# A change to a kernel

A Trainium2 kernel in raw Bass. Each change is traced through the code before it is run; then its result is given, and at the end why.

## The inputs

From the reference program:

~~~python
D_MODEL = 1024
BATCH = 1
SEQ = 256
DEPTH = 2
N_HEADS = 16
HEAD_DIM = D_MODEL // N_HEADS
ATTN_W = N_HEADS * HEAD_DIM
DIL_PAIRS = ((128, 1), (512, 4), (2048, 16))
N_DIL = len(DIL_PAIRS)
BLOCK = 128
KV_RANK = 256
N_IDX_HEADS = 8
IDX_DIM = 64
TOPK_MAX = 256
N_MEM = 256
N_CROSS_HEADS = 4
CROSS_HEAD_DIM = 64
CROSS_WIDTH = N_CROSS_HEADS * CROSS_HEAD_DIM
REL_BUCKETS = 32
REL_MAX_DIST = 2048
D_FF_DENSE = 2816
N_EXPERTS = 8
TOP_K_EXPERTS = 2
D_FF_EXPERT = 3584
RMS_EPS = 1e-6
NEG_INF = -1e30
A_IN = N_DIL * ATTN_W + 2 * ATTN_W + CROSS_WIDTH
B_IN = ATTN_W + KV_RANK + N_IDX_HEADS * IDX_DIM + IDX_DIM + N_IDX_HEADS + CROSS_WIDTH
OUT_IN = ATTN_W + CROSS_WIDTH
N_EVEN = (DEPTH + 1) // 2
N_ODD = DEPTH // 2
kernel_name = "hybrid_dilated_dsa_moe_decoder"
_drawn_inputs = setup_inputs
def setup_inputs(seed: int = 0) -> dict:
    key = jax.random.key(seed)
    ks = iter(jax.random.split(key, 32))
    nrm = lambda shape, fan_in: jax.random.normal(next(ks), shape, jnp.float32) * (fan_in ** -0.5)
    gain = lambda shape: 1.0 + 0.02 * jax.random.normal(next(ks), shape, jnp.float32)
    D = D_MODEL
    return {
        "x": jax.random.normal(next(ks), (BATCH, SEQ, D), jnp.float32),
        "mem": jax.random.normal(next(ks), (BATCH, N_MEM, D), jnp.float32),
        "rel_bias": 0.2 * jax.random.normal(next(ks), (REL_BUCKETS, N_HEADS), jnp.float32),
        "mem_norm": gain((D,)),
        "final_norm": gain((D,)),
        "mixer_norm": gain((DEPTH, D)),
        "ffn_norm": gain((DEPTH, D)),
        "w_mem_kv": nrm((DEPTH, D, 2 * CROSS_WIDTH), D),
        "w_out": nrm((DEPTH, OUT_IN, D), OUT_IN),
        "even_w_in": nrm((N_EVEN, D, A_IN), D),
        "even_w_gate": nrm((N_EVEN, D, D_FF_DENSE), D),
        "even_w_up": nrm((N_EVEN, D, D_FF_DENSE), D),
        "even_w_down": nrm((N_EVEN, D_FF_DENSE, D), D_FF_DENSE),
        "odd_w_in": nrm((N_ODD, D, B_IN), D),
        "odd_kv_norm": gain((N_ODD, KV_RANK)),
        "odd_w_uk": nrm((N_ODD, KV_RANK, N_HEADS, HEAD_DIM), KV_RANK),
        "odd_w_uv": nrm((N_ODD, KV_RANK, N_HEADS, HEAD_DIM), KV_RANK),
        "odd_w_router": nrm((N_ODD, D, N_EXPERTS), D),
        "odd_w_gate": nrm((N_ODD, N_EXPERTS, D, D_FF_EXPERT), D),
        "odd_w_up": nrm((N_ODD, N_EXPERTS, D, D_FF_EXPERT), D),
        "odd_w_down": nrm((N_ODD, N_EXPERTS, D_FF_EXPERT, D), D_FF_EXPERT),
    }
def setup_inputs(seed=0):
    import zlib
    import numpy as np
    out = dict(_drawn_inputs(seed))
    spreads = {}
    factors = {'mem_norm': 4.842, 'final_norm': 2.879, 'odd_kv_norm': 3.261}
    for name, (base, spread) in spreads.items():
        noise = np.random.default_rng([zlib.crc32(name.encode()), seed]).standard_normal(out[name].shape)
        drawn = base * np.exp(spread * noise) if base else spread * noise
        out[name] = __import__('jax').numpy.asarray(drawn.astype(out[name].dtype))
    for name, factor in factors.items():
        out[name] = (out[name] * factor).astype(out[name].dtype)
    return out
~~~

## The kernel

This version passes the check below. Parts that the changes do not touch are left out, as marked.

~~~python
import math
from contextlib import ExitStack
import numpy as np
import concourse.bass as bass
from concourse import mybir
F32 = mybir.dt.float32
F32R = mybir.dt.float32r
I32 = mybir.dt.int32
U32 = mybir.dt.uint32
ALU = mybir.AluOpType
ACT = mybir.ActivationFunctionType
P = 128
D = 1024
DC = D // P
SEQ = 256
TT = SEQ // P
HEADS, HD = 16, 64
PAIRS = HEADS // 2
XPAIRS = 2
NPAIR = PAIRS + XPAIRS
# ... lines 21 to 24 left out
NBR = 3
# ... lines 26 to 33 left out
EXPERTS = 8
# ... lines 35 to 38 left out
CAP = 128
EXTRA = 2 * SEQ // (CAP + 1)
NPASS = EXPERTS + EXTRA
COLS = NPASS + 1
RING = 7
UNIT = 1024
HALF = 2 * UNIT
SLOTS = 6
LATE = PAIRS - 1
NARROW = DC * EXPERTS
COPIES = 32
CAUSAL = P + SEQ
C_ID, C_MASK, C_TRI, C_ONES, C_IOTA, C_HOT = 0, 128, 1152, 1280, 1408, 1540
C_TOK, C_ROW = 1536, 1538
C_N = C_HOT + 384
G_MEM, G_MIX0, G_FFN0, G_MIX1, G_FFN1, G_KV, G_N = 0, 8, 16, 24, 32, 40, 42
# ... lines 55 to 60 left out
def shape_constants():
    c = np.zeros((P, C_N), np.float32)
    row, col = np.arange(P)[:, None], np.arange(P)[None, :]
# ... lines 64 to 83 left out
ORDER = [(kind, j, q) for kind, j in STAGES for q in range(stage_units(kind, j))]
PASS_UNITS = len(ORDER)
# ... lines 86 to 99 left out
IDX_KEY, IDX_Q, IDX_W, IDX_C = 0, 1, 5, 6
# ... lines 101 to 106 left out
class Units:
    def __init__(self):
        self.slot, self.previous, self.loads, self.at = [], [], [], {}
        last, loaded = [None] * SLOTS, [0] * SLOTS
        def add(key, slot, loads=1):
# ... lines 112 to 119 left out
        for l in range(2):
# ... lines 121 to 123 left out
            for key in late_units(l):
                if key[0] == "pair":
                    add(key, (5, 0)[key[2] - PAIRS] if l == 0 else (5, 4)[key[2] - PAIRS])
                else:
                    add(key, (key[2] + 1) % SLOTS)
            if l == 0:
                for n in range(len(FFN)):
                    add(("ffn", n), n % SLOTS)
                for n in range(8):
                    add(("idx", n), n % SLOTS, 2 if n == IDX_KEY else 1)
        add(("router", 0), SLOTS - 1)
        self.count = len(self.slot)
U = Units()
BASE = U.count
assert all(U.slot[BASE - SLOTS + u] == u for u in range(SLOTS)) and PASS_UNITS % SLOTS == 0
def along(i, first, values):
    if isinstance(i, int):
        return values[i - first]
    step = values[1] - values[0]
    assert all(b - a == step for a, b in zip(values, values[1:]))
    return i * step + (values[0] - first * step)
class Pair:
# ... lines 146 to 162 left out
    def bank(self, m):
# ... lines 164 to 169 left out
    last = PAIRS // 2 - 3
# ... lines 171 to 179 left out
def build(nc, x, mem, rel_bias, gains, final_norm, consts, w_mem_kv, w_out, even_w_in, even_w_gate,
# ... lines 181 to 200 left out
    Q_X = (NBR + 2) * D
# ... lines 202 to 204 left out
    O_X = O_WI + IDX_HEADS
    with ExitStack() as ctx:
        def sb(name, shape, dt=F32):
            return ctx.enter_context(nc.sbuf_tensor(name, shape, dt))
        def sem(name):
            return ctx.enter_context(nc.semaphore(name))
        ps = ctx.enter_context(nc.psum_tensor("ps", [P, 8, 512], F32))
        big = sb("big", [P, RING * HALF])
        raw = [big[:, s * UNIT:(s + 1) * UNIT] for s in range(SLOTS)]
# ... lines 214 to 218 left out
        X = sb("X", [P, TT, D])
        XH = sb("XH", [P, TT, D])
        h_two = sb("h_two", [P, DC, 2, SEQ], F32R)
        h_hi, h_lo = h_two[:, :, 0, :], h_two[:, :, 1, :]
        m_hi = sb("m_hi", [P, NPAIR, SEQ], F32R)
        m_lo = sb("m_lo", [P, NPAIR, SEQ], F32R)
        con = sb("con", [P, C_N])
        gn = sb("gn", [P, G_N])
        relb = sb("relb", [BUCKETS, HEADS])
        z = sb("z", [P, NBR * CAUSAL])
        pr = sb("pr", [P, NBR * CAUSAL])
        tmp = sb("tmp", [P, CAUSAL])
        pn = sb("pn", [P, 512])
# ... lines 232 to 238 left out
        small = sb("small", [P, 64])
# ... lines 240 to 245 left out
        rt = selm
        itab = sb("itab", [P, 5], I32)
        uidx = sb("uidx", [P, TT, 8], U32)
        row_next = sb("row_next", [P, 1], I32)
        row_now = sb("row_now", [P, 1], I32)
        nar = vT[0:8, :]
        ebuf = qT[0:HEADS, :, :, :].rearrange("h r b n -> h (r b n)")[:, 0:384]
        ident = con[:, C_ID:C_ID + P]
        tri = con[:, C_TRI:C_TRI + P]
        ones = con[:, C_ONES:C_ONES + P]
        iota = con[:, C_IOTA:C_IOTA + P]
        iota8 = con[:, C_IOTA:C_IOTA + 8]
        causal = con[:, C_MASK + 768:C_MASK + 1024]
        ss, ms, sd, rstd = (small[:, i:i + 2] for i in (0, 2, 4, 6))
# ... lines 260 to 272 left out
        esg, eh = qT[:, :, :, :].rearrange("p r b n -> p (r b n)")[:, 0:WIDE], pr[:, 0:WIDE]
        e_all = h_two[:, :, :, :].rearrange("p c s n -> p (c s n)").rearrange("p (s r k n) -> p s r k n", s=2, r=2, k=WIDE // P)
        e_hi, e_lo = e_all[:, 0, :, :, :], e_all[:, 1, :, :, :]
        g_hi = m_hi[:, 0:4, :].rearrange("p c n -> p (c n)").rearrange("p (c n) -> p c n", c=DC)
        g_lo = m_lo[:, 0:4, :].rearrange("p c n -> p (c n)").rearrange("p (c n) -> p c n", c=DC)
# ... lines 278 to 287 stand in the diff
        assert COLS <= 12
        slotc = rt[:, 128:152].rearrange("p (t k) -> p t k", t=2)
        gatec = rt[:, 152:176].rearrange("p (t k) -> p t k", t=2)
        dlt, ex2, den2, g1, g2 = (rt[:, i:i + 2] for i in (176, 178, 180, 182, 184))
        qss = small[:, 16:20].rearrange("p (t k) -> p t k", t=TT)
        fma, fms, fsd, frs = (small[:, i:i + 2] for i in (20, 22, 24, 26))
        over, pa, pb, pc = (rt[:, i:i + 8] for i in (192, 200, 208, 216))
        ind = rt[:, 224:248].rearrange("p (k e) -> p k e", k=EXTRA)
        tabf = rt[:, 256:260]
        known = rt[:, 260:264].rearrange("p (t k) -> p t k", t=2)
        gate_next, gate_now = rt[:, 264:265], rt[:, 265:266]
        tok256, row256 = con[:, C_TOK:C_TOK + 2], con[:, C_ROW:C_ROW + 1]
        s_con, s_rel, s_idn, s_gns, s_one = map(sem, ("consts_in", "rel_in", "ident_in", "gains_in", "one_ready"))
        s_x, s_mem = ([sem(f"{n}{t}_in") for t in range(TT)] for n in ("x", "mem"))
        s_e, s_eb, s_scrw, s_bias, s_bm = map(sem, ("rel_rows", "rel_rows_sb", "rows_out", "bias_in", "bias_masked"))
        s_ss, s_ms, s_sd, s_rstd, s_xh, s_ntr, s_nhi, s_nlo = map(
            sem, ("sum_squares", "mean_square", "root", "rstd", "normalised", "norm_turned", "norm_hi", "norm_lo"))
        s_nma = sem("mean_square_part")
        s_gs, s_us, s_gc, s_uc = map(sem, ("gate_summed", "up_summed", "gate_half_copied", "up_half_copied"))
        s_xrow, s_diag, s_rb, s_rbe, s_gr = map(
            sem, ("routed_rows", "rstd_diagonal", "rstd_spread", "rstd_spread_sb", "gate_scaled"))
        s_xr, s_row0 = map(sem, ("residual_added", "row_quarter_complete"))
        s_raw = [sem(f"raw_in{s}") for s in range(SLOTS)]
        s_hi, s_lo, s_used = map(sem, ("unit_hi", "unit_lo", "unit_used"))
        names = ("evacuated", "turned_v", "values", "scores", "scores_read", "masked", "max", "exp",
                 "added", "summed", "third_left", "third_read", "probs", "probs_turned", "probsT", "mixed", "mix_hi", "mix_lo", "dve_rden")
        s_at = [{n: sem(f"{n}{l}") for n in names} for l in range(2)]
        s_me = sem("mem_evacuated")
        s_plo = sem("unit_lo_by_pool")
        s_fs, s_fh, s_fhi, s_fa = map(sem, ("ffn_silu", "ffn_hidden", "ffn_hidden_hi", "ffn_hidden_lo"))
        s_wi, s_qie, s_wie = map(sem, ("idx_weights_turned", "idx_qk_sb", "idx_weights_sb"))
# ... lines 319 to 327 stand in the diff
        s_im, s_idx, s_saved, s_rows, s_put, s_xback, s_now = map(
            sem, ("index_summed", "index_ready", "rows_saved", "rows_fetched", "rows_added", "x_back", "row_now_set"))
        s_silu, s_h, s_ht, s_ehi, s_elo, s_y, s_cmb, s_xadd = map(
            sem, ("silu_done", "hidden", "hidden_turned", "hidden_hi", "hidden_lo", "y_out", "combined", "x_added"))
        s_fin, s_out, s_fgin = map(sem, ("final", "stored", "final_gain_in"))
        s_yt, s_qss, s_fma, s_fms, s_fsd, s_frs, s_fg = map(
            sem, ("last_y_half", "quarter_squares", "final_mean_part", "final_mean", "final_root", "final_rstd",
                  "gained"))
        NORM_MEM, NORM_MIX0, NORM_FFN0, NORM_MIX1, NORM_FFN1, NORM_END = range(6)
        GCOL = (G_MEM, G_MIX0, G_FFN0, G_MIX1, G_FFN1)
        QT = 2 * TT
        PLAIN = (NORM_FFN0, NORM_FFN1)
        XH_AT = {NORM_MEM: 0, NORM_MIX0: QT, NORM_MIX1: 2 * QT}
        XR = {NORM_MIX0: 0, NORM_FFN0: QT, NORM_MIX1: 2 * QT, NORM_FFN1: 3 * QT}
# ... lines 342 to 372 left out
        def norm_bank(c):
            return ps[:, (0, 1, 5, 6)[c % 4], 0:SEQ]
        def mem_bank(l, values):
# ... lines 376 to 381 stand in the diff
            return ps[:, 6:8, :].rearrange("p k n -> p (k n)")[:, 0:FTS[j]]
        def width(pair, m):
            return RC * P if pair.kind == "odd" and m > 0 else UNIT
# ... lines 385 to 394 left out
        def _(sp):
            def load(i, first, units, src, n=UNIT):
# ... lines 397 to 399 left out
                slot = U.slot[units[0]]
                dst = raw[slot][:, 0:n].rearrange("p (c n) -> p c n", c=src.shape[1])
                sp.dma_start(dst, src).then_inc(s_raw[slot], 16)
            def mat(pair, m):
                l, g = pair.l, pair.g
                if pair.cross:
                    col = (Q_X, O_X)[l] + (g - PAIRS) * P
# ... lines 407 to 472 left out
            def half_free(i, before):
                sp.wait_ge(s_lo, before + 2 * (i - RING) + 2)
            load(0, 0, [U.at[("router", 0)]], w_router, NARROW)
            sp.wait_ge(s_at[1]["scores_read"], 2 * PAIRS + 1)
            for i in range(4):
                half_load(i, 0)
            sp.wait_ge(s_lo, BASE)
            for i in range(4, RING):
                half_load(i, 0)
            for i in range(RING, HALVES):
                half_free(i, BASE)
                half_load(i, 0)
            sp.wait_ge(s_at[1]["mixed"], 2 * NPAIR + 1)
            sp.dma_start(fin_gain, bass.AP(final_norm.tensor, 0, [[0, P], [1, D]])).then_inc(s_fgin, 16)
            with sp.Fori(1, EXPERTS) as p:
# ... lines 488 to 494 stand in the diff
                with sp.If(n_pass > EXPERTS + k):
                    for i in range(HALVES):
                        half_free(i, PASS_UNITS * (EXPERTS + k) + BASE)
                        half_load(i, e)
            sp.wait_ge(s_added, n_pass + 1)
            sp.dma_start(X[:, :, :], sum_rows[0:SEQ, :].rearrange("(t p) d -> p t d", p=P)).then_inc(s_xback, 16)
            for t in range(TT):
                sp.wait_ge(s_fin, 2 * t + 2)
                sp.dma_start(out_d[:, t, :], XH[:, t, :]).then_inc(s_out, 16)
            sp.wait_ge(s_out, 16 * TT)
        @block.gpsimd
        def _(pool):
            pool.dma_start(gn[:, :], gains).then_inc(s_gns, 16)
            pool.dma_start(con[0:BUCKETS, C_HOT:C_N], consts[0:BUCKETS, C_HOT:C_N]).then_inc(s_rel, 16)
# ... lines 509 to 538 left out
            for g in range(2):
                for m in range(3):
                    u = U.at[("pair", 1, g, m)]
                    slot, n = U.slot[u], width(pair_at(1, g), m)
                    pool.wait_ge(s_hi, u + 1)
                    nc.gpsimd.tensor_tensor(w_lo[:, slot, 0:n], raw[slot][:, 0:n], w_hi[:, slot, 0:n].bitcast(F32),
                                            ALU.subtract).then_inc(s_plo, 1)
            def save(rows, tile, count):
                pool.dma_start(rows[0:SEQ, :].rearrange("(t p) d -> p t d", p=P), tile[:, :, :]).then_inc(s_saved, 16)
# ... lines 548 to 553 stand in the diff
            pool.sem_inc(s_added, 1)
            pool.wait_ge(s_tab, 1)
            n_pass = pool.value_load(itab[0:1, 0:1], min_val=EXPERTS, max_val=NPASS)
            with pool.Fori(0, n_pass) as p:
                pool.wait_ge(s_y, p + 1)
                pool.wait_ge(s_now, p + 1)
                pool.sem_inc(s_turn, 1)
# ... lines 561 to 563 left out
                pool.sem_inc(s_added, 1)
                pool.wait_ge(s_idx, p + 2)
                pool.sem_inc(s_turn, 1)
# ... lines 567 to 572 left out
        def _(pe):
            mm, tr = nc.tensor.matmul, nc.tensor.transpose
# ... lines 575 to 578 left out
            def split(i, first, units, c, n=UNIT):
                pe.wait_ge(s_lo, along(i, first, [u + 1 for u in units]))
                slot = U.slot[units[0]]
# ... lines 582 to 586 left out
            def tok(t):
                return slice(t * P, (t + 1) * P)
            def keep_warm(n, bank):
                two = h_two[:, 0, :, :].rearrange("p s n -> p (s n)")
                for _ in range(n):
                    mm(ps[:, bank, :], h_hi[:, 0, 0:P], two, start=True, stop=True)
            def norm_turn(k, chunks=range(4)):
                for c in chunks:
                    if DC * k + c >= 4:
                        pe.wait_ge(s_nlo, DC * k + c - 3)
                    if c % (DC // 2) == 0:
                        if k in PLAIN:
                            pe.wait_ge(s_xr, XR[k] - 1 + c // (DC // 2))
                        else:
                            pe.wait_ge(s_xh, XH_AT[k] + TT + TT * (c // (DC // 2)))
                    for t in range(TT):
                        last = tr(norm_bank(c)[:, tok(t)], (X if k in PLAIN else XH)[:, t, c * P:(c + 1) * P], ident)
                    last.then_inc(s_ntr, 1)
# ... lines 605 to 770 left out
            def ffn_unit(i, first, ns, start=False, stop=False, norm=None):
# ... lines 772 to 787 left out
                bank = (4 if kind == "gate" else 6) + par
                for k in range(DC):
# ... lines 790 to 793 left out
                    last = mm(ps[:, bank, 0:SEQ], w[1][:, k, :], h_hi[:, k, :], start=False, stop=k == DC - 1,
                              skip_group_check=True)
# ... lines 796 to 814 left out
            def narrow(u, sb_count):
                product(ps[0:8, 7, 0:SEQ], split(0, 0, [u], DC, NARROW), HS, DC, NORM_FFN1 if sb_count == 2 else None)
                yield
                pe.wait_ge(s_nar, sb_count)
                for t in range(TT):
                    last = tr(ps[:, 7, 256 + t * 8:256 + (t + 1) * 8], nar[:, tok(t)], ident[0:8, 0:8])
                yield last
# ... lines 822 to 824 left out
            turning = narrow(U.at[("idx", IDX_W)], 1)
# ... lines 826 to 833 left out
            for h in range(IDX_HEADS):
# ... lines 835 to 841 left out
                mm(ps[:, h % 2, P:CAUSAL], qiT[r, h // 2, P:SEQ], kiT[r, :], start=True, stop=True).then_inc(s_isc, 1)
            latent(0)
            latent(1)
            def turn_latent():
                keep_warm(8, 4)
                pe.wait_ge(s_cch, 4)
                for c in range(RC):
                    for t in range(TT):
                        last = tr(ps[:, 2, c * SEQ + t * P:c * SEQ + (t + 1) * P], cN[:, t, c * P:(c + 1) * P], ident)
                last.then_inc(s_ctr, 1)
                keep_warm(8, 4)
# ... lines 853 to 877 stand in the diff
                pe.wait_ge(s_rows, 16 * p)
                for c in range(DC):
                    last = tr(ps[:, gather_bank(c), (c % 4) * P:(c % 4 + 1) * P], picked[:, c * P:(c + 1) * P], ident)
                    if c % 4 == 3:
                        last.then_inc(s_gat, 1)
            def index(p):
                pe.wait_ge(s_S, p + 1)
# ... lines 885 to 887 left out
            def combine_last():
                pe.wait_ge(s_S, n_pass + 2)
# ... lines 890 to 899 left out
            def expert_unit(u, p):
                kind, j, q = ORDER[u]
                pe.wait_ge(s_lo, PASS_UNITS * p + BASE + u + 1)
                slot = u % SLOTS
# ... lines 904 to 924 left out
                last.then_inc(s_used, 1)
            def turn_hidden(j, p):
                pe.wait_ge(s_h, NT * p + j + 2)
                pe.wait_ge(s_elo, NT * p + j + 1)
# ... lines 929 to 935 stand in the diff
            index(0)
            with pe.Fori(0, n_pass) as p:
                for u in range(PASS_UNITS):
# ... lines 939 to 954 left out
        def _(act):
            A = nc.scalar.activation
            def hi(i, first, units, n=UNIT):
                slot = U.slot[units[0]]
                act.wait_ge(s_raw[slot], along(i, first, [16 * U.loads[u] for u in units]))
                prev = [U.previous[u] for u in units]
                if prev[0] is not None:
                    act.wait_ge(s_used, along(i, first, [p + 1 for p in prev]))
                nc.scalar.copy(w_hi[:, slot, 0:n], raw[slot][:, 0:n]).then_inc(s_hi, 1)
# ... lines 964 to 966 left out
            def norm_stats(k):
                src = XH if k == NORM_MEM else X
                if k == NORM_MEM:
                    act.wait_ge(s_one, 1)
                    A(small[:, 56:57], small[:, 57:58], ACT.Sqrt)
                elif k == NORM_MIX0:
                    act.wait_ge(s_rstd, 1)
                if k > NORM_MIX0:
                    act.wait_ge(s_con, 16)
                    A(small[:, 56:57], con[:, C_ONES:C_ONES + 1], ACT.Sqrt)
                if k == NORM_END:
                    act.wait_ge(s_xadd, TT)
                for t in range(TT):
                    if t == 1 and k in PLAIN:
                        norm_hi(k)
                    if k <= NORM_MIX0:
                        act.wait_ge((s_mem, s_x)[k][t], 16)
                        A((z, pr)[t][:, 0:D], src[:, t, :], ACT.Square, accum_out=ss[:, t:t + 1]).then_inc(s_ss, 1)
                    else:
                        for hf in range(2):
                            act.wait_ge(s_xr, XR[k] - QT + 2 * t + hf + 1)
                            if k == NORM_FFN1 and (t, hf) == (1, 1):
                                narrow_out(U.at[("router", 0)], 2)
                            q = slice(hf * 512, (hf + 1) * 512)
                            A((z, pr)[t][:, q], src[:, t, q], ACT.Square, accum_out=qss[:, t, hf:hf + 1]).then_inc(s_ss, 1)
                act.wait_ge(s_ms, k + 1)
                A(sd, ms, ACT.Sqrt).then_inc(s_sd, 1)
            def norm_hi(k, behind=None):
                act.wait_ge(s_gns, 16)
                dst = m_hi if k == NORM_MEM else h_hi
                for c in range(DC):
                    act.wait_ge(s_ntr, DC * k + c + 1)
                    A(dst[:, c, :], norm_bank(c), ACT.Copy,
                      scale=gn[:, GCOL[k] + c:GCOL[k] + c + 1]).then_inc(s_nhi, 1)
# ... lines 1001 to 1179 left out
            act.wait_ge(s_used, U.at[("idx", IDX_C + 1)] + 1)
# ... lines 1181 to 1186 left out
            A(sd, ms, ACT.Sqrt).then_inc(s_cch, 1)
            act.wait_ge(s_wie, 2)
            for t in range(TT):
                last = A(cN[:, t, :], ps[:, 5 + t, 0:RANK], ACT.Copy, scale=rstd[:, t:t + 1])
            last.then_inc(s_cch, 1)
            act.wait_ge(s_ctr, 1)
# ... lines 1193 to 1199 stand in the diff
                act.wait_ge(s_ring[s], 16 * (HALVES // RING * p + i // RING + 1))
                act.wait_ge(s_used, PASS_UNITS * p + BASE + u - SLOTS + 1)
# ... lines 1202 to 1213 stand in the diff
                for c in range(DC):
                    if c % 4 == 0:
                        act.wait_ge(s_gat, 2 * p + c // 4 + 1)
                    last = A(g_hi[:, c, :], ps[:, gather_bank(c), (c % 4) * P:(c % 4 + 1) * P], ACT.Copy,
                             scale=gn[:, G_FFN1 + c:G_FFN1 + c + 1])
# ... lines 1219 to 1225 left out
            def y_out(p, n=D):
                act.wait_ge(s_used, PASS_UNITS * p + BASE)
                act.wait_ge(s_now, p + 1)
                act.wait_ge(s_added, p + 1)
                A(ysb[:, 0:n], ps[:, 4:6, :].rearrange("p k n -> p (k n)")[:, 0:n], ACT.Copy,
                  scale=gate_now).then_inc(s_y, 1)
# ... lines 1232 to 1262 left out
            for t in range(TT):
                for hf in range(2):
                    act.wait_ge(s_xadd, 2 * t + hf + 1)
                    A((pr, esg)[t][:, hf * 512:(hf + 1) * 512], X[:, t, hf * 512:(hf + 1) * 512], ACT.Square,
                      accum_out=qss[:, t, hf:hf + 1]).then_inc(s_qss, 1)
# ... lines 1268 to 1273 left out
        def _(dve):
# ... lines 1275 to 1277 left out
            def lo(i, first, units, n=UNIT):
                slot = U.slot[units[0]]
                dve.wait_ge(s_hi, along(i, first, [u + 1 for u in units]))
                rest(w_lo[:, slot, 0:n], raw[slot][:, 0:n], w_hi[:, slot, 0:n]).then_inc(s_lo, 1)
# ... lines 1282 to 1294 left out
            def norm_rows(k):
                src = XH if k == NORM_MEM else X
                if k <= NORM_MIX0:
                    dve.wait_ge(s_ss, TT * (k + 1))
                    V.tensor_scalar(ms, ss, 1.0 / D, EPS, ALU.mult, ALU.add).then_inc(s_ms, 1)
                else:
                    n = TT * (NORM_MIX0 + 1) + QT * (k - NORM_FFN0)
                    dve.wait_ge(s_ss, n + 3)
                    V.tensor_scalar(fma, qss[:, :, 0], 1.0 / D, EPS, ALU.mult, ALU.add).then_inc(s_nma, 1)
                    dve.wait_ge(s_nma, k - NORM_MIX0)
                    dve.wait_ge(s_ss, n + 4)
                    V.scalar_tensor_tensor(out=ms, in0=qss[:, :, 1], scalar=1.0 / D, in1=fma, op0=ALU.mult,
                                           op1=ALU.add).then_inc(s_ms, 1)
                if k in PLAIN:
                    return
                norm_root(k)
                if k == NORM_MIX0:
                    dve.wait_ge(s_ntr, DC)
                for hf in range(2):
                    q = slice(hf * 512, (hf + 1) * 512)
                    for t in range(TT):
                        V.tensor_scalar(XH[:, t, q], src[:, t, q], rstd[:, t:t + 1], None, ALU.mult).then_inc(s_xh, 1)
            def norm_lo(k, behind=None):
                hi_, lo_ = (m_hi, m_lo) if k == NORM_MEM else (h_hi, h_lo)
                for c in range(DC):
                    dve.wait_ge(s_nhi, DC * k + c + 1)
                    rest_scaled(lo_[:, c, :], norm_bank(c), gn[:, GCOL[k] + c:GCOL[k] + c + 1],
                                hi_[:, c, :]).then_inc(s_nlo, 1)
                    if behind is not None:
                        behind(c)
# ... lines 1325 to 1365 left out
                    V.tensor_tensor(tmp[:, :], tmp[:, :], pv[:, 2, :], ALU.add).then_inc(S["summed"], 1)
# ... lines 1367 to 1543 left out
            def choose_keys():
# ... lines 1545 to 1549 left out
                for k in range(TOPK // 8):
                    meanwhile(k)
                    dve.wait_ge(s_tk, n)
                    for t, (a, b) in enumerate(tiles):
                        last = V.max(ms8[:, t, :], scr[:, cur, a:b])
                    last.then_inc(s_tk, 1)
                    dve.wait_ge(s_tk, n + 1)
                    for t, (a, b) in enumerate(tiles):
                        last = V.match_replace(scr[:, 1 - cur, a:b], ms8[:, t, :], scr[:, cur, a:b], TAKEN)
                    last.then_inc(s_tk, 1)
                    cur, n = 1 - cur, n + 2
                dve.wait_ge(s_tk, n)
                V.tensor_scalar(scr[:, 1 - cur, :], scr[:, cur, :], -1e35, NEG, ALU.is_gt, ALU.mult).then_inc(s_tk, 1)
                dve.wait_ge(s_tk, n + 1)
                V.tensor_tensor(selm[:, 0:P], scr[:, 1 - cur, 0:P], causal[:, P:SEQ], ALU.add)
# ... lines 1565 to 1571 stand in the diff
                rest(w_lo[:, slot, :], ring[ring_slot(i)][:, (u % 2) * UNIT:(u % 2 + 1) * UNIT], w_hi[:, slot, :]).then_inc(s_lo, 1)
# ... lines 1573 to 1611 stand in the diff
                    last = V.tensor_scalar(Sg[:, t, :], iota, at, None, ALU.is_equal)
                return last
            def knowledge(p):
                one = slice(p, p + 1) if isinstance(p, int) else bass.ds(p, 1)
                V.tensor_copy(known[:, :, 1:2], gatec[:, :, one])
                return V.tensor_tensor(known[:, :, 0], tok256, slotc[:, :, one].rearrange("p t o -> p (t o)"), ALU.subtract)
            def index_out(p):
# ... lines 1619 to 1670 stand in the diff
                                       gn[:, G_FFN1 + c:G_FFN1 + c + 1], g_hi[:, c, :])
                    if c % 4 == 3:
                        last.then_inc(s_glo, 1)
            def hidden_lo(j, p):
# ... lines 1675 to 1677 left out
            def one_pass(p, last):
                for u in range(SLOTS, PASS_UNITS):
                    v = u - SLOTS
                    kind, j, q = ORDER[v]
                    if kind == "up" and v == last_unit(kind, j):
                        dve.wait_ge(s_silu, NT * p + j + 2)
                        dve.wait_ge(s_used, PASS_UNITS * p + BASE + v + 1)
                        V.tensor_tensor(eh[:, 0:FTS[j]], esg[:, 0:FTS[j]],
                                        ps[:, 2:4, :].rearrange("p k n -> p (k n)")[:, 0:FTS[j]], ALU.mult).then_inc(s_h, 1)
                        if j == 1:
                            dve.wait_ge(s_im, p + 1)
                            knowledge(p + 1)
                            pick(p + 1).then_inc(s_S, 1)
                    if v == INDEX_AT:
                        dve.wait_ge(s_added, p + 2)
                        V.tensor_copy(row_now[:, :], row_next[:, :])
                        V.tensor_copy(gate_now, gate_next).then_inc(s_now, 1)
                        dve.wait_ge(s_now, p + 2)
# ... lines 1696 to 1698 left out
                    if v in TURN_AT:
                        hidden_lo(TURN_AT.index(v), p)
                    expert_lo(u, p)
                if not last:
# ... lines 1703 to 1709 stand in the diff
            n_pass = dve.value_load(itab[0:1, 0:1], min_val=EXPERTS, max_val=NPASS)
            n_last = dve.value_load(itab[0:1, 4:5], min_val=EXPERTS - 1, max_val=NPASS - 1)
            with dve.Fori(0, n_last) as p:
                one_pass(p, False)
            one_pass(n_last, True)
            pick(n_pass - 1).then_inc(s_S, 1)
            dve.wait_ge(s_sgt, 1)
            V.tensor_copy(SGT, ps[:, 2, 0:256]).then_inc(s_sgte, 1)
            dve.wait_ge(s_used, PASS_UNITS * n_pass + BASE)
            dve.wait_ge(s_added, n_pass + 1)
            V.tensor_scalar(ysb[:, 512:D], ps[:, 5, :], gate_now, None, ALU.mult).then_inc(s_yt, 1)
            def add_rows(t, hf):
                dve.wait_ge(s_cmb, 2 * t + hf + 1)
# ... lines 1723 to 1776 left out
~~~

## The check

Each version is built for the chip and then run in the instruction-level simulator with its race detector on. The run must end, and the outputs must be finite and agree with the reference within bounds. A version can fail by a data race, a semaphore race, a deadlock, NaN or inf, wrong values, a read of memory that it has not written, or a refusal by the build. The simulator fills memory that was never written with NaN and refuses most reads of bytes that still belong to an earlier tile.

## Change 1, to the kernel above

~~~diff
--- before.py
+++ after.py
@@ -278,10 +278,15 @@
         ysb = z[:, 0:D]
         fin_gain = qiT[:, :, :].rearrange("p c n -> p (c n)")
         Sg = pn[:, 0:256].rearrange("p (t s) -> p t s", t=TT)
+        Sg_rstd = pn[:, 256:512].rearrange("p (t s) -> p t s", t=TT)
         picked = XH[:, 0, :]
         SGT = kiT[:, :]
-        lg, sel, gate_e, oh0, oh1 = (rt[:, i:i + 16].rearrange("p (t k) -> p t k", t=2)
-                                     for i in (0, 16, 32, 48, 64))
+        lg, sel, gate_e = (rt[:, i:i + 16].rearrange("p (t k) -> p t k", t=2) for i in (0, 16, 32))
+        oh = rt[:, 48:80].rearrange("p (t r k) -> p t r k", t=2, r=2)
+        oh0, oh1 = oh[:, :, 0, :], oh[:, :, 1, :]
+        absent = rt[:, 268:284].rearrange("p (t k) -> p t k", t=2)
+        xT = XH[:, :, :].rearrange("p t d -> p (t d)").rearrange("p (c n) -> p c n", c=DC)
+        w_rg = tmp[:, 256:320].rearrange("p (c e) -> p c e", c=DC)
         top8 = rt[:, 80:96].rearrange("p (t k) -> p t k", t=2)
         idxf = rt[:, 96:112].rearrange("p (t k) -> p t k", t=2)
         slot1 = rt[:, 112:128].rearrange("p (t k) -> p t k", t=2)
@@ -319,9 +324,11 @@
         s_cch, s_ctr, s_chi, s_clo, s_isc, s_rl, s_acc, s_sel, s_tk = map(
             sem, ("latent_chain", "latent_turned", "latent_hi", "latent_lo", "idx_scores", "idx_relu", "idx_added",
                   "keys_chosen", "topk_chain"))
-        s_cnt, s_nar, s_lg, s_ex2, s_rch, s_sl, s_rank, s_tab = map(
-            sem, ("counts_read", "narrow_sb", "logits", "gate_exp", "route_chain", "chosen", "ranked", "passes_known"))
+        s_nar, s_ex2, s_rch, s_sl, s_rank, s_tab = map(
+            sem, ("narrow_sb", "gate_exp", "route_chain", "chosen", "ranked", "passes_known"))
         s_ring = [sem(f"ring_in{s}") for s in range(RING)]
+        s_rowt, s_xta, s_xtd, s_dlt, s_S0 = map(
+            sem, ("rows_turned", "rowsT_by_act", "rowsT_by_dve", "logit_gap", "first_pick"))
         s_S, s_gat, s_ghi, s_glo, s_sgt, s_sgte = map(
             sem, ("pick_ready", "gathered", "tokens_hi", "tokens_lo", "put_turned", "putT"))
         s_added, s_turn = map(sem, ("sums_settled", "pool_turn"))
@@ -376,6 +383,7 @@
             return ps[:, ((3, 4), (2, 7))[l][values], :]
         def out_banks(t):
             return (ps[:, 2:4, :], ps[:, 4:8:3, :])[t]
+        ROW_GROUPS = ((0, (0, 1)), (1, (2, 3)), (5, (4, 5)), (6, (6,)), (2, (7,)))
         def gather_bank(c):
             return (1, 3)[c // 4]
         def hidden_banks(j):
@@ -488,7 +496,7 @@
                 for i in range(HALVES):
                     half_free(i, PASS_UNITS * p + BASE)
                     half_load(i, p)
-            sp.wait_ge(s_tab, 1)
+            sp.wait_ge(s_tab, 2)
             n_pass = sp.value_load(itab[0:1, 0:1], min_val=EXPERTS, max_val=NPASS)
             for k in range(EXTRA):
                 e = sp.value_load(itab[0:1, 1 + k:2 + k], min_val=0, max_val=EXPERTS - 1)
@@ -548,6 +556,10 @@
                 pool.dma_start(rows[SEQ:SEQ + CAP, :], tile[:, 0, :]).then_inc(s_saved, 16)
             pool.wait_ge(s_xr, QT * 3)
             save(sum_rows, X, 0)
+            pool.wait_ge(s_used, U.at[("router", 0)] + 1)
+            pool.wait_ge(s_rstd, NORM_FFN1 + 1)
+            for t in range(TT):
+                nc.gpsimd.tensor_scalar(XH[:, t, :], X[:, t, :], rstd[:, t:t + 1], None, ALU.mult).then_inc(s_xrow, 1)
             pool.wait_ge(s_xrow, TT)
             save(token_rows, XH, 2)
             pool.wait_ge(s_saved, 4 * 16)
@@ -853,25 +865,35 @@
             pe.wait_ge(s_rl, IDX_HEADS)
             pe.wait_ge(s_wie, 1)
             stream(1, behind_queries=turn_latent)
-            norm_turn(NORM_FFN1)
-            turning = narrow(U.at[("router", 0)], 2)
-            next(turning)
-            next(turning).then_inc(s_lg, 1)
-            keep_warm(8, 2)
+            for n, (bank, chunks) in enumerate(ROW_GROUPS):
+                if n in (0, 2):
+                    pe.wait_ge(s_xr, XR[NORM_FFN1] - 1 + n // 2)
+                for k, c in enumerate(chunks):
+                    for t in range(TT):
+                        last = tr(ps[:, bank, k * SEQ + t * P:k * SEQ + (t + 1) * P], X[:, t, c * P:(c + 1) * P], ident)
+                last.then_inc(s_rowt, 1)
+            pe.wait_ge(s_lo, BASE)
+            for n, (bank, chunks) in enumerate(ROW_GROUPS):
+                pe.wait_ge((s_xta, s_xtd)[n in (1, 4)], n // 4 + 1 if n in (1, 4) else (1, None, 2, 3)[n])
+                for c in chunks:
+                    for t in range(TT):
+                        last = mm(ps[:, 3, t * 8:(t + 1) * 8], xT[:, c, tok(t)], w_rg[:, c, :], start=c == 0 and t == 0,
+                                  stop=c == DC - 1, skip_group_check=True)
+            last.then_inc(s_used, 1)
+            for _ in range(4):
+                mm(ps[:, 4, :], m_hi[:, 0, 0:P], m_hi[:, 0:2, :].rearrange("p c n -> p (c n)"), start=True, stop=True)
             pe.wait_ge(s_sl, 1)
             mm(ps[:, 6, 0:8], tri, sel[:, 0, :], start=True, stop=True)
             mm(ps[:, 6, 8:16], ones, sel[:, 0, :], start=True, stop=False)
-            mm(ps[:, 6, 8:16], tri, sel[:, 1, :], start=False, stop=True)
-            mm(ps[:, 6, 16:24], ones, sel[:, 0, :], start=True, stop=False)
-            mm(ps[:, 6, 16:24], ones, sel[:, 1, :], start=False, stop=True).then_inc(s_rank, 1)
+            mm(ps[:, 6, 8:16], tri, sel[:, 1, :], start=False, stop=True).then_inc(s_rank, 1)
+            mm(ps[:, 7, 0:8], ones, sel[:, 0, :], start=True, stop=False)
+            mm(ps[:, 7, 0:8], ones, sel[:, 1, :], start=False, stop=True).then_inc(s_rank, 1)
             def gather_first():
-                keep_warm(3, 2)
-                pe.wait_ge(s_S, 1)
-                pe.wait_ge(s_xrow, TT)
+                pe.wait_ge(s_S0, 1)
                 for c in range(DC):
                     for t in range(TT):
-                        last = mm(ps[:, gather_bank(c), (c % 4) * P:(c % 4 + 1) * P], XH[:, t, c * P:(c + 1) * P], Sg[:, t, :],
-                                  start=(t == 0), stop=(t == TT - 1))
+                        last = mm(ps[:, gather_bank(c), (c % 4) * P:(c % 4 + 1) * P], X[:, t, c * P:(c + 1) * P],
+                                  Sg_rstd[:, t, :], start=(t == 0), stop=(t == TT - 1))
                     if c % 4 == 3:
                         last.then_inc(s_gat, 1)
             def gather(p):
@@ -929,7 +951,6 @@
                 for k in range(FTS[j] // P):
                     last = tr(hidden_banks(j)[:, tok(k)], eh[:, tok(k)], ident)
                 last.then_inc(s_ht, 1)
-            pe.wait_ge(s_cnt, 1)
             gather_first()
             pe.wait_ge(s_tab, 1)
             n_pass = pe.value_load(itab[0:1, 0:1], min_val=EXPERTS, max_val=NPASS)
@@ -1193,7 +1214,7 @@
             for c in range(RC):
                 A(c_hi[:, c, :], ps[:, 2, c * SEQ:(c + 1) * SEQ], ACT.Copy, scale=gn[:, G_KV + c:G_KV + c + 1]).then_inc(s_chi, 1)
             stream(1, 3)
-            hi(0, 0, [U.at[("router", 0)]], NARROW)
+            act.sem_inc(s_hi, 1)
             def expert_hi(u, p):
                 i, slot = u // 2, u % SLOTS
                 s = ring_slot(i)
@@ -1202,12 +1223,26 @@
                 nc.scalar.copy(w_hi[:, slot, :], ring[s][:, (u % 2) * UNIT:(u % 2 + 1) * UNIT]).then_inc(s_hi, 1)
             for u in range(3):
                 expert_hi(u, 0)
-            norm_stats(NORM_FFN1)
-            act.wait_ge(s_rstd, NORM_FFN1 + 1)
-            for t in range(TT):
-                A(XH[:, t, :], X[:, t, :], ACT.Copy, scale=rstd[:, t:t + 1]).then_inc(s_xrow, 1)
+            A(small[:, 56:57], con[:, C_ONES:C_ONES + 1], ACT.Sqrt)
             expert_hi(3, 0)
-            act.wait_ge(s_rch, 3)
+            def square(t, hf):
+                act.wait_ge(s_xr, XR[NORM_FFN1] - QT + 2 * t + hf + 1)
+                q = slice(hf * 512, (hf + 1) * 512)
+                A((z, pr)[t][:, q], X[:, t, q], ACT.Square, accum_out=qss[:, t, hf:hf + 1]).then_inc(s_ss, 1)
+            def row_group(n):
+                bank, chunks = ROW_GROUPS[n]
+                act.wait_ge(s_rowt, n + 1)
+                nc.scalar.copy(xT[:, chunks[0]:chunks[-1] + 1, :],
+                               ps[:, bank, 0:SEQ * len(chunks)].rearrange("p (c n) -> p c n", n=SEQ)).then_inc(s_xta, 1)
+            square(0, 0)
+            square(0, 1)
+            for n in (0, 2, 3):
+                row_group(n)
+            square(1, 0)
+            square(1, 1)
+            act.wait_ge(s_ms, NORM_FFN1 + 1)
+            A(sd, ms, ACT.Sqrt).then_inc(s_sd, 1)
+            act.wait_ge(s_dlt, 1)
             A(ex2, dlt, ACT.Exp).then_inc(s_ex2, 1)
             act.sem_inc(s_silu, 1)
             def gathered(p):
@@ -1565,7 +1600,11 @@
                 V.tensor_tensor(selm[:, P:CAUSAL], scr[:, 1 - cur, P:CAUSAL], causal, ALU.add).then_inc(s_sel, 1)
                 dve.wait_ge(s_sel, 1)
             stream(1)
-            lo(0, 0, [U.at[("router", 0)]], NARROW)
+            u = U.at[("router", 0)]
+            dve.wait_ge(s_raw[U.slot[u]], 16 * U.loads[u])
+            V.tensor_tensor(w_rg, raw[U.slot[u]][:, 0:NARROW].rearrange("p (c e) -> p c e", c=DC),
+                            gn[:, G_FFN1:G_FFN1 + DC].rearrange("p (c o) -> p c o", o=1).broadcast_to([P, DC, EXPERTS]),
+                            ALU.mult).then_inc(s_lo, 1)
             def expert_lo(u, p):
                 i, slot = u // 2, u % SLOTS
                 dve.wait_ge(s_hi, PASS_UNITS * p + BASE + u + 1)
@@ -1573,39 +1612,48 @@
             for u in range(3):
                 expert_lo(u, 0)
             residual(3, U.at[("out", 1, NPAIR - 1)] + 1, out_banks)
-            norm_lo(NORM_FFN1)
+            for n in (1, 4):
+                bank, chunks = ROW_GROUPS[n]
+                dve.wait_ge(s_rowt, n + 1)
+                V.tensor_copy(xT[:, chunks[0]:chunks[-1] + 1, :],
+                              ps[:, bank, 0:SEQ * len(chunks)].rearrange("p (c n) -> p c n", n=SEQ)).then_inc(s_xtd, 1)
+            expert_lo(3, 0)
             chain = [0]
             def link(ins):
                 chain[0] += 1
                 ins.then_inc(s_rch, 1)
                 dve.wait_ge(s_rch, chain[0])
-            dve.wait_ge(s_lg, 1)
-            V.tensor_copy(lg, ps[:, 7, 256:272].rearrange("p (t k) -> p t k", t=TT)).then_inc(s_tk, 1)
+            dve.wait_ge(s_used, U.at[("router", 0)] + 1)
+            V.tensor_copy(lg, ps[:, 3, 0:16].rearrange("p (t k) -> p t k", t=TT)).then_inc(s_tk, 1)
             n = TOPK_STEPS + 2
             dve.wait_ge(s_tk, n)
             for t in range(TT):
                 last = V.max(top8[:, t, :], lg[:, t, :])
             last.then_inc(s_tk, 1)
             dve.wait_ge(s_tk, n + 1)
-            V.tensor_tensor(dlt, top8[:, :, 1], top8[:, :, 0], ALU.subtract)
-            norm_rows(NORM_FFN1)
-            V.memset(slotc, -1.0)
-            V.memset(gatec, 0.0)
             for t in range(TT):
                 last = V.max_index(uidx[:, t, :], top8[:, t, :], lg[:, t, :])
             link(last)
             link(V.tensor_copy(idxf, uidx[:, :, :]))
+            link(V.tensor_tensor(oh, iota8.rearrange("p (t r k) -> p t r k", t=1, r=1).broadcast_to([P, TT, 2, EXPERTS]),
+                                 idxf[:, :, 0:2].rearrange("p t (r o) -> p t r o", o=1).broadcast_to([P, TT, 2, EXPERTS]),
+                                 ALU.is_equal))
+            V.tensor_tensor(sel, oh0, oh1, ALU.add).then_inc(s_sl, 1)
+            V.tensor_tensor(dlt, top8[:, :, 1], top8[:, :, 0], ALU.subtract)
+            norm_rows(NORM_FFN1)
+            dve.wait_ge(s_sl, 1)
+            V.tensor_scalar(absent, sel, 4.0 * SEQ, -4.0 * SEQ, ALU.mult, ALU.add)
+            V.memset(slotc, -1.0)
+            V.memset(gatec, 0.0)
             norm_root(NORM_FFN1)
-            V.tensor_tensor(dlt, dlt, rstd, ALU.mult)
-            for t in range(TT):
-                V.tensor_scalar(oh0[:, t, :], iota8, idxf[:, t, 0:1], None, ALU.is_equal)
-                last = V.tensor_scalar(oh1[:, t, :], iota8, idxf[:, t, 1:2], None, ALU.is_equal)
-            link(last)
-            V.tensor_tensor(sel, oh0, oh1, ALU.add).then_inc(s_sl, 1)
+            V.tensor_tensor(dlt, dlt, rstd, ALU.mult).then_inc(s_dlt, 1)
             dve.wait_ge(s_rank, 1)
             rank = ps[:, 6, 0:16].rearrange("p (t k) -> p t k", t=TT)
-            link(V.scalar_tensor_tensor(out=slot1, in0=rank, scalar=1.0, in1=sel, op0=ALU.add, op1=ALU.mult))
-            link(V.tensor_scalar(slotc[:, :, 0:EXPERTS], slot1, 1.0, None, ALU.subtract))
+            link(V.tensor_tensor(slotc[:, :, 0:EXPERTS], rank, absent, ALU.add))
+            for t in range(TT):
+                last = V.tensor_scalar(Sg_rstd[:, t, :], iota, slotc[:, t, 0:1], rstd[:, t:t + 1], ALU.is_equal, ALU.mult)
+            last.then_inc(s_S0, 1)
+            V.scalar_tensor_tensor(out=slot1, in0=rank, scalar=1.0, in1=sel, op0=ALU.add, op1=ALU.mult)
             def pick(p):
                 for t in range(TT):
                     at = slotc[:, t, p:p + 1] if isinstance(p, int) else slotc[:, t, bass.ds(p, 1)]
@@ -1619,52 +1667,57 @@
                 dve.wait_ge(s_im, p + 1)
                 V.tensor_scalar(row_next[:, :], ps[:, 6, 0:1], row256, None, ALU.add)
                 V.tensor_copy(gate_next, ps[:, 6, 1:2]).then_inc(s_idx, 1)
-            pick(0).then_inc(s_S, 1)
-            V.tensor_scalar(over, ps[:, 6, 16:24], CAP + 0.5, None, ALU.is_gt).then_inc(s_cnt, 1)
+            dve.wait_ge(s_rank, 2)
+            link(V.tensor_scalar(over, ps[:, 7, 0:8], CAP + 0.5, None, ALU.is_gt))
+            V.tensor_copy(pa[:, 0:1], over[:, 0:1])
+            link(V.tensor_tensor(pa[:, 1:8], over[:, 1:8], over[:, 0:7], ALU.add))
+            V.tensor_copy(pb[:, 0:2], pa[:, 0:2])
+            link(V.tensor_tensor(pb[:, 2:8], pa[:, 2:8], pa[:, 0:6], ALU.add))
+            V.tensor_copy(pc[:, 0:4], pb[:, 0:4])
+            link(V.tensor_tensor(pc[:, 4:8], pb[:, 4:8], pb[:, 0:4], ALU.add))
+            for k in range(EXTRA):
+                V.scalar_tensor_tensor(out=ind[:, k, :], in0=pc, scalar=k + 1.0, in1=over,
+                                       op0=ALU.is_equal, op1=ALU.mult)
+            link(V.tensor_scalar(tabf[:, 0:1], pc[:, 7:8], float(EXPERTS), None, ALU.add))
+            V.tensor_copy(row_now[:, :], row256)
+            V.memset(gate_now, 0.0).then_inc(s_now, 1)
+            V.tensor_scalar(itab[:, 4:5], tabf[:, 0:1], 1.0, None, ALU.subtract)
+            V.tensor_copy(itab[:, 0:1], tabf[:, 0:1]).then_inc(s_tab, 1)
             dve.wait_ge(s_ex2, 1)
             link(V.tensor_scalar(den2, ex2, 1.0, None, ALU.add))
-            V.tensor_copy(pa[:, 0:1], over[:, 0:1])
-            V.tensor_tensor(pa[:, 1:8], over[:, 1:8], over[:, 0:7], ALU.add)
             link(V.reciprocal(g1, den2))
-            V.tensor_copy(pb[:, 0:2], pa[:, 0:2])
-            V.tensor_tensor(pb[:, 2:8], pa[:, 2:8], pa[:, 0:6], ALU.add)
             for t in range(TT):
                 V.tensor_scalar(gate_e[:, t, :], oh0[:, t, :], g1[:, t:t + 1], None, ALU.mult)
             link(V.tensor_tensor(g2, ex2, g1, ALU.mult))
-            V.tensor_copy(pc[:, 0:4], pb[:, 0:4])
-            V.tensor_tensor(pc[:, 4:8], pb[:, 4:8], pb[:, 0:4], ALU.add)
             for t in range(TT):
                 last = V.scalar_tensor_tensor(out=gatec[:, t, 0:EXPERTS], in0=oh1[:, t, :], scalar=g2[:, t:t + 1],
                                               in1=gate_e[:, t, :], op0=ALU.mult, op1=ALU.add)
             link(last)
-            for k in range(EXTRA):
-                V.scalar_tensor_tensor(out=ind[:, k, :], in0=pc, scalar=k + 1.0, in1=over,
-                                       op0=ALU.is_equal, op1=ALU.mult)
-            link(V.tensor_scalar(tabf[:, 0:1], pc[:, 7:8], float(EXPERTS), None, ALU.add))
+            knowledge(0)
+            pick(0).then_inc(s_S, 1)
             junks = [0]
             def summed(a, add, b, into):
                 junk = tmp[:, junks[0]:junks[0] + 8]
                 junks[0] += 8
                 return V.scalar_tensor_tensor(out=junk, in0=a, scalar=1.0 if add is None else add, in1=b,
                                               op0=ALU.mult if add is None else ALU.add, op1=ALU.mult, accum_out=into)
-            for k in range(EXTRA):
-                summed(iota8, None, ind[:, k, :], tabf[:, 1 + k:2 + k])
-                for t in range(TT):
-                    col = slice(EXPERTS + k, EXPERTS + k + 1)
-                    summed(slot1[:, t, :], 4.0 * SEQ, ind[:, k, :], slotc[:, t, col])
-                    last = summed(gatec[:, t, 0:EXPERTS], None, ind[:, k, :], gatec[:, t, col])
-            link(last)
-            link(V.tensor_scalar(slotc[:, :, EXPERTS:NPASS], slotc[:, :, EXPERTS:NPASS], 4.0 * SEQ + 1 + CAP, None,
-                                 ALU.subtract))
-            V.tensor_copy(row_now[:, :], row256)
-            V.memset(gate_now, 0.0).then_inc(s_now, 1)
-            knowledge(0)
-            V.tensor_scalar(itab[:, 4:5], tabf[:, 0:1], 1.0, None, ALU.subtract)
-            V.tensor_copy(itab[:, 0:4], tabf).then_inc(s_tab, 1)
+            def tables():
+                for k in range(EXTRA):
+                    summed(iota8, None, ind[:, k, :], tabf[:, 1 + k:2 + k])
+                    for t in range(TT):
+                        col = slice(EXPERTS + k, EXPERTS + k + 1)
+                        summed(slot1[:, t, :], 4.0 * SEQ, ind[:, k, :], slotc[:, t, col])
+                        last = summed(gatec[:, t, 0:EXPERTS], None, ind[:, k, :], gatec[:, t, col])
+                link(last)
+                link(V.tensor_scalar(slotc[:, :, EXPERTS:NPASS], slotc[:, :, EXPERTS:NPASS], 4.0 * SEQ + 1 + CAP, None,
+                                     ALU.subtract))
+                V.tensor_copy(itab[:, 1:4], tabf[:, 1:4]).then_inc(s_tab, 1)
             dve.sem_inc(s_h, 1)
             dve.sem_inc(s_elo, 1)
             def gathered(p):
                 for c in range(DC):
+                    if c == DC // 2 and isinstance(p, int) and p == 0:
+                        tables()
                     if c % 4 == 0:
                         dve.wait_ge(s_ghi, 2 * p + c // 4 + 1)
                     last = rest_scaled(g_lo[:, c, :], ps[:, gather_bank(c), (c % 4) * P:(c % 4 + 1) * P],
@@ -1703,7 +1756,7 @@
                     for u in range(SLOTS):
                         expert_lo(u, p + 1)
             gathered(0)
-            for u in range(3, SLOTS):
+            for u in range(4, SLOTS):
                 expert_lo(u, 0)
             index_out(0)
             dve.wait_ge(s_tab, 1)
~~~

### Trace

1. The diff, hunk by hunk.
   - Views: `Sg_rstd` on pn[256:512], `oh` on rt[48:80], `absent` on rt[268:284], `xT` on XH, `w_rg` on tmp[256:320].
   - Semaphores: `s_cnt` and `s_lg` go. `s_rowt`, `s_xta`, `s_xtd`, `s_dlt`, `s_S0` come.
   - `ROW_GROUPS` uses banks 0, 1, 5, 6, 2.
   - SP waits for `s_tab` 2.
   - Pool makes the normalised rows in XH.
   - PE transposes raw X, forms logits in bank 3, ranks in bank 6, counts in bank 7, and does the first gather from X.
   - ACT replaces `hi(router)` by `act.sem_inc(s_hi, 1)`, then squares and copies row groups.
   - DVE makes `w_rg`, copies groups 1 and 4, and reorders routing. `tables()` moves into `gathered(0)`, and `expert_lo(3, 0)` moves earlier.

2. Does X hold final values when transposed? The squares wait for 8+2t+hf+1, so the residual completes (0,0), (0,1), (1,0), (1,1) at 9, 10, 11, 12. PE waits for 11 before groups 0 and 1 (chunks 0 to 3, first half of both tiles), and for 12 before groups 2, 3 and 4. For n=2 the expression is 12-1+1 = 12. Closed.

3. PSUM under the transposes. `out_banks` are 2, 3 and 4, 7. At count 11 DVE still reads bank 7, while PE writes banks 0 and 1. Banks 5, 6, 2 and later 3 follow count 12, when the residual reads are over. ACT reads 0, 5, 6 and DVE reads 1, 2, each after its `s_rowt` value. The logits go to bank 3, which neither engine reads then.

4. Semaphore values of the logit loop. n=0: `s_xta` 1. n=1: `s_xtd` 1. n=2: `s_xta` 2. n=3: `s_xta` 3. n=4: `s_xtd` 2. ACT copies groups 0, 2, 3 in that order, DVE copies 1, 4. The conditional keeps index 4 out of the four-tuple. All match.

5. Accumulation in bank 3. Only c=0, t=0 has `start`. The Trainium skill's PSUM page says that this clears the bits of the bank, so t=1's first matmul overwrites its own columns 8:16 and later ones add. In bank 6 the second `start` comes after columns 0:8 are complete, so their data stays. Counts go to bank 7, so DVE can read `rank` in bank 6 while PE writes bank 7. Sound.

6. XH as `xT`. The earlier readers are the layer 1 turns on PE, finished before PE's `s_rowt`. Pool overwrites XH after `s_used >= U.at[("router", 0)] + 1`, which the last logit matmul raises. That matmul waited for every ACT and DVE copy. Pool's target is XH and its source X, with rstd behind `s_rstd` 5. `s_xrow` TT precedes the DMA. `gather_first` no longer reads XH, so the later row fetch into `picked` meets no PE reader. This tensor_scalar, a multiply on SBUF operands, is legal for Pool.

7. `w_rg`. DVE waits for the router's raw load, multiplies by gains, and raises `s_lo` to BASE, for which PE waits. SP's later ring loads also wait for `s_lo` BASE, so raw slot 5 is read by then. The junk of `tables` is 3·5·8 = 120 columns of tmp, below 256. Other layer 1 users of tmp are left out.

8. `act.sem_inc(s_hi, 1)`: can it meet a wait meant for the copy before it? The last out unit is BASE-2, and DVE's `lo` for it waits for `s_hi` BASE-1. The PSUM page says that sequencer instructions do not wait for earlier engine work to complete. If the ACT queue ends `stream(1, 3)` with the copy of out 9 in flight, BASE-2 plus this increment gives BASE-1 early. Whether other ACT work and a wait, such as for the last pair's mixture, stand between is in omitted lines. The following expert waits begin at BASE+1 and need all copies, since ACT completes in order. This stays an open risk, not a finding.

9. Slot reuse with `hi(router)` gone. w_hi slot 5 is next written by expert unit 5, behind `s_used` BASE. Unit 3 on ACT waits for `s_used` BASE-2, which is out 8, the previous owner of slot 3. DVE's `expert_lo(3, 0)` waits for `s_hi` BASE+4, and `range(4, SLOTS)` later does the other two, so none is doubled.

10. DVE arithmetic on its own results. `oh` is linked before `sel`, and `s_sl` is awaited before `absent`. `absent` is read after `norm_root`, whose rstd users elsewhere follow it directly, so it must end with a wait. `dlt` is written before the `s_nma` wait in `norm_rows`. Each of `over`, `pa`, `pb`, `pc`, `den2`, `g1`, `g2` has a link before its reader. `oh`'s operands have three free dimensions. The scalar-operand page names three 3-D patterns for one layout, and partitions travel separately on the SBUF page, so they fit.

11. Values. A chosen token gets rank+0, as (rank+1)·1-1 did. Others get rank-1024, which never equals an iota of 0..127. `known` meets such rows only with a zero in Sg. Extra columns still use `slot1`, now written before `tables()`. The first gather is X times one-hot times rstd, the same product as before, and the gain follows in ACT.

12. `dlt` times rstd precedes `s_dlt`, and ACT's Exp waits for it. `ex2` returns through `s_ex2`. Squares raise `s_ss` by four, and `s_ms` 5 and `s_sd` are each raised once. ACT's chain of s_xr, s_rowt, s_ms, s_dlt needs nothing that DVE holds behind `s_ex2`. No cycle.

13. Tables. Cell 4, then cell 0 of `itab`, are written before `s_tab` 1. Cells 1 to 3 come before `s_tab` 2, and only SP reads them, after 2. The other engines load cell 0 while cells 1 to 3 are written, which are other bytes. `knowledge(0)` now precedes the `s_S` increment for which `index(0)` waits. Extra columns of slotc are ready before `pick(1)`. `over` has been read from bank 7 before `s_tab` 1, and before that PE writes only banks 1 and 3.

14. Dummy matmuls read m_hi and write bank 4. ACT's later `g_hi` write follows `s_gat` from later PE work, and PE completes matmuls in order. Removed `s_nlo`, `s_nhi`, `s_ntr` and `s_nar` counts have no later printed waits.

15. Forecast: the printed orderings hold. The riskiest new access is Pool's overwrite of XH under the `xT` reads, closed by Pool's wait on `s_used` for the router. The remaining doubt is the bare `s_hi` increment of step 8, a semaphore race if nothing separates it from the last copy.

Verdict before the run: it passes the check (chance of passing: 64 in 100).

### Result

The version failed with a semaphore race.

~~~text
SemaphoreRace: Activation (I-6832) increments semaphore 140:unit_hi from 170 to 171 and is not ordered after DVE (I-9253)'s wait for it >= 170, which can be met by Activation (I-6829) (incremented it to 170) and also by this update: on hardware the wait may pass after either.
~~~

## Trying a fix

Step 8 found this: I-6832 is `act.sem_inc(s_hi, 1)`, 170 to 171 (BASE), unordered after copy I-6829, to 170 (BASE-1), on which DVE's I-9253 waits. To keep the bare increment, the repair must order it after that copy; Activation waiting for `s_hi` BASE-1 does so and keeps the expert counts.

~~~diff
--- before.py
+++ after.py
@@ -1215,4 +1215,5 @@
                 A(c_hi[:, c, :], ps[:, 2, c * SEQ:(c + 1) * SEQ], ACT.Copy, scale=gn[:, G_KV + c:G_KV + c + 1]).then_inc(s_chi, 1)
             stream(1, 3)
+            act.wait_ge(s_hi, U.at[("router", 0)])
             act.sem_inc(s_hi, 1)
             def expert_hi(u, p):
~~~

The router's index is BASE-1, so the new wait is met only once every earlier copy has raised `s_hi`, and the bare increment then follows all that the DVE wait counted. No count moves, and no cycle can arise, because those copies stand before the wait in Activation's own order. The remaining risk is a second fault that the first one hid, such as left-out users of `tmp`, `pn` or `XH` in the change's new orderings. Chance of passing: 77 in 100.

The patched version passed the check.

The run confirms that ordering the bare increment behind the earlier copies clears the race and that no second fault shows; it does not show the patched version on a chip. The patch cures the fault. It gives up Activation's issuing past copies in flight there. A wait for `s_lo` at `BASE - 1` is another place to mend. Equating 170 with BASE-1 leans on left-out lines of `Units`.

## Why change 1 failed

A later increment that could meet a wait in an earlier one's place must be ordered after that wait, or after the increments which the wait counts.

The kernel before the change had `hi(0, 0, [U.at[("router", 0)]], NARROW)` there. Its increment rode on an ACT copy, which finishes after the preceding one because ACT is strict FIFO.

The Trainium skill's PSUM page says that a sequencer-only semaphore operation waits only for dispatch of earlier work. A chip could therefore let DVE subtract a stale `w_hi` and write a wrong `w_lo`. How often was not run.

The trace in hindsight. Step 8 reached the right line and the right arithmetic, "gives BASE-1 early", then set it down as "an open risk, not a finding". It assumed that a wait in omitted lines, "such as for the last pair's mixture", might separate the two increments.

That wait would likely not help, since the mixture is an input to the out products and does not depend on the last out unit's copy. To keep the bare increment, ACT needs an explicit drain or a wait from which that copy's completion follows, such as its own `s_hi` count, as in the patched version, or that unit's `lo`.

In the printed code, `hi` waits only for raw data and the slot's previous use. Even `expert_hi(3, 0)`, issued after the bare increment, waits for `s_used` of only `BASE - 2`, reached before the last out unit is used.

Step 15 then wrote that "the printed orderings hold", which is false for this increment, named the Pool overwrite of XH as the riskiest access and forecast a pass, though step 8 held the stronger suspicion. Step 9's counts stand.

To carry over. When an engine copy that carried a semaphore increment is replaced by a bare `sem_inc` on the same semaphore, find the wait met by the increment just before it. Require something that orders the bare increment after that wait, or at least after the completion of the copy that is meant to meet it, since a sequencer increment does not wait for the copy in flight.
